# A change to a kernel

A Trainium2 kernel in raw Bass. Each change is traced through the code before it is run; then its result is given, and at the end why.

## The inputs

From the reference program:

~~~python
D_MODEL = 1024
BATCH = 1
SEQ = 256
DEPTH = 1
HG_HEADS = 4
HG_DK = 128
HG_DV = 128
HG_KEY_WIDTH = HG_HEADS * HG_DK
HG_WIDTH = HG_HEADS * HG_DV
HG_CHUNK = 64
MB_HEADS = 8
MB_DH = 64
MB_WIDTH = MB_HEADS * MB_DH
MB_BLOCK = 256
MB_TOPK = 3
MB_QCHUNK = 16
REL_BUCKETS = 32
REL_MAX_DIST = 128
N_GROUPS = 4
EXPERTS_PER_GROUP = 8
N_EXPERTS = N_GROUPS * EXPERTS_PER_GROUP
TOP_K = 2
EXPERT_HIDDEN = 512
MOE_BLOCK = 128
DN_ALPHA = (2.0 * DEPTH) ** 0.25
DN_BETA = (8.0 * DEPTH) ** -0.25
NORM_EPS = 1e-5
IN_SIZES = (HG_KEY_WIDTH, HG_KEY_WIDTH, HG_WIDTH, HG_WIDTH, MB_WIDTH, MB_WIDTH, MB_WIDTH, D_MODEL, D_MODEL)
IN_COLS = sum(IN_SIZES)
DEPTH_2 = 2
FOX_HEADS = 8
FOX_HEAD_DIM = 64
DIFF_HEADS = 4
DIFF_HEAD_DIM = 64
DIFF_V_DIM = 2 * DIFF_HEAD_DIM
FOX_WIDTH = FOX_HEADS * FOX_HEAD_DIM
DIFF_WIDTH = DIFF_HEADS * DIFF_V_DIM
MIX_WIDTH = FOX_WIDTH + DIFF_WIDTH
D_FF = 2816
Q_BLOCK = 128
ROPE_THETA = 10000.0
FFN_RES_WEIGHT = 0.5
IN_COLS_2 = int(sum(IN_SPLITS))
def setup_inputs(seed=0):
    out = dict(first_inputs(seed))
    for name, value in second_inputs(seed + 1).items():
        if name != "x":
            out[name + "_2"] = value
    return out
def setup_inputs(seed=0):
    import zlib
    import numpy as np
    out = dict(_drawn_inputs(seed))
    spreads = {}
    factors = {'lb_logits': 3.875,
     'hg_norm_g': 2.798,
     'rel_bias': 3.114,
     'b_group': 4.058,
     'b_expert': 4.35,
     'ffn1_norm_2': 4.287,
     'lambda_q1_2': 4.528,
     'diff_subln_2': 17.005,
     'ffn2_norm_2': 5.815,
     'final_norm_2': 7.493,
     'mix_norm_2': 2.973,
     'lambda_q2_2': 3.714,
     'lambda_k2_2': 3.305}
    for name, (base, spread) in spreads.items():
        noise = np.random.default_rng([zlib.crc32(name.encode()), seed]).standard_normal(out[name].shape)
        drawn = base * np.exp(spread * noise) if base else spread * noise
        out[name] = __import__('jax').numpy.asarray(drawn.astype(out[name].dtype))
    for name, factor in factors.items():
        out[name] = (out[name] * factor).astype(out[name].dtype)
    return out
~~~

## The kernel

This version passes the check below. Parts that the changes do not touch are left out, as marked.

~~~python
import math
from contextlib import ExitStack
import numpy as np
import concourse.bass as bass
from concourse import mybir
F32 = mybir.dt.float32
F32R = mybir.dt.float32r
I32 = mybir.dt.int32
ALU = mybir.AluOpType
ACT = mybir.ActivationFunctionType
AX = mybir.AxisListType
P = 128
T = 256
TT = T // P
D = 1024
KB = D // P
HG_HEADS = 4
SUB = 16
NSUB = T // SUB
MB_HEADS = 8
DH = 64
BUCKETS = 32
# ... lines 23 to 28 left out
LAYERS = 2
D_FF = 2816
CHUNKS = D_FF // P
EPS = 1e-5
ALPHA = 2.0 ** 0.25
NEG = -1e30
PER_SLOT = 24
SLOT = PER_SLOT * P
RING = 8
PLACES = (6, 7, 0, 1, 5)
HI_BUFS = 3
PART_A = 16
FIRST_RAW = 4
VCOLS = 256
V_SLOTS = 4
T_BLOCKS = 36
FIRST_SLOTS = 16 + 6
EXPERT_SLOTS = 4
MOE_SLOTS = EXPERTS * EXPERT_SLOTS
WIN = 32
PAIRED = 8
MIX_ORDER = ("d0", "d1", "v2", "d2", "d3", "f0", "f1", "v3", "f2", "f3", "v0", "v1")
WITH_FORGET = MIX_ORDER.index("v2")
FORGET_BANKS = (6, 7)
HEADS_AT = ("d0", "d1", "d2", "d3", "f0", "f1", "f2", "f3")
# ... lines 54 to 62 stand in the diff
ASSIGNED = T * TOP_K
ROUTER_AT = 8 * P
FIRST_UNITS = 22
LAYER_UNITS = len(MIX_ORDER)
LOCAL = T
SEEN = (slice(0, P), slice(P, 3 * P))
# ... lines 69 to 77 left out
    at, out = 0, {}
# ... lines 79 to 82 left out
PAIRS = KB // 2
# ... lines 84 to 87 left out
FIRST_V_UNIT = 9
# ... lines 89 to 109 left out
THIRDS = 3
FIRST_UNREAD = 8
THIRD = SLOT // THIRDS
FIRST_SPLIT = FIRST_SLOTS + 2 * (THIRDS - 1)
# ... lines 114 to 116 left out
        self.eng, self.sem, self.n = eng, sem, 0
# ... lines 118 to 131 left out
def program(nc, x_in, first_w, moe_w, layer_w, consts_in, late_in, iota_in, params_in, rows_in, b_v_in, out):
    ctx = ExitStack()
    with ctx:
        def sb(name, shape, dt=F32):
            return ctx.enter_context(nc.sbuf_tensor(name, shape, dt))
        def overlaid(name, shape, before, parts, after):
            with nc.sbuf_tensor(name, shape, F32) as first:
                pass
            if before:
                sb(f"{name}_before", [P, before])
            later = [sb(part, [P, *s], F32R) for part, s in parts.items()]
            if after:
                sb(f"{name}_after", [P, after])
            return first, *later
        sems = {}
        def S(name):
            if name not in sems:
                sems[name] = ctx.enter_context(nc.semaphore(name))
            return sems[name]
# ... lines 151 to 158 left out
        ring, lo_first, w_hi, lo_last = overlaid("ring", [P, RING, SLOT], 0, {
            "lo_first": (2, SLOT), "w_hi": (HI_BUFS, SLOT), "lo_last": (3, SLOT)}, 0)
        x_t = sb("x_t", [P, KB, T])
# ... lines 162 to 170 stand in the diff
        negb_tile = sb("negb", [P, 12])
# ... lines 172 to 177 left out
        band = sb("band", [P, 8, SUB])
        decays = sb("decays", [P, 2, 4 * NSUB])
# ... lines 180 to 190 stand in the diff
                n = math.prod(shape)
                v = area[:, at:at + n]
# ... lines 193 to 203 left out
        mq, mk, grow, bias = one["mq"], one["mk"], one["grow"], one["bias"]
# ... lines 205 to 210 left out
        bias_row = probs_t[0:8, 0, :, :].rearrange("p a t -> p (a t)")
# ... lines 212 to 225 left out
        counts_t = probs[0:EXPERTS, 2, :, :].rearrange("p a t -> p (a t)")
        three = carve({"qk": (16, T), "od": (4, T), "ncum": (T,), "ffn": (4, T),
# ... lines 228 to 239 stand in the diff
            return one["gates"][:, b, :] if b < 8 else one["gates_mid"][:, b - 8, :] if b < 12 else f_hg[:, b - 12, :]
# ... lines 241 to 279 left out
        def param(name, i, n=1, parts=P):
            at = p_at[name][0] + i
            return params[0:parts, at:at + n]
# ... lines 283 to 288 left out
        def norm_gain(value, b):
            if value > 3 * LAYERS:
                return param("final", b)
            return gain((value - 1) // 3, ("ffn1", "mix", "ffn2")[(value - 1) % 3], b)
        def lam_init(layer, i):
            at = c_at["lam_init"][0] + 2 * layer + i
            return consts[:, at:at + 1]
# ... lines 296 to 332 stand in the diff
        layer_full = [S(f"layer_full{i}") for i in range(len(PLACES))]
        moe_full = ring_full + [layer_full[i] for i in AREA_FULL]
# ... lines 335 to 341 left out
        ones, ident = const("ones"), const("ident")
        seen = probs[:, :, :, :].rearrange("p u j t -> p u (j t)")[:, :, 0:3 * P]
        seen_t = probs_t[:, :, :, :].rearrange("p u j t -> p u (j t)")[:, :, 0:3 * P]
        block = ctx.enter_context(nc.Block())
        @block.sync
        def _(sp):
# ... lines 348 to 396 left out
            for q in range(LAYERS * LAYER_SLOTS):
                at = q % len(PLACES)
                if q == len(PLACES) - 1:
# ... lines 400 to 406 stand in the diff
                    sp.wait_ge(S("qk_read"), PAIRED * layer + i + 1)
                    for b in range(P // 32):
                        to, of = slice(32 * b, 32 * b + 32), slice(32 * (b ^ 1), 32 * (b ^ 1) + 32)
                        sp.dma_start(partner[to, pair, :], qk[of, pair, :]).then_inc(partner_landed[i % 2], 16)
# ... lines 411 to 414 left out
            sp.wait_ge(S("stored"), 16 * PAIRS)
        @block.gpsimd
        def _(pool):
            own = Chain(pool, S("pool_own"))
# ... lines 419 to 432 stand in the diff
                    for unit in range(2 * (n % 2), 2 * (n % 2) + 2):
# ... lines 434 to 456 left out
            def front_folded(n):
                pool.wait_ge(S("x_updates"), PAIRS * (n - 1) + 2)
                pool.tensor_tensor(h_t[:, 0:2, :], x_t[:, 0:2, :], x_t[:, 2:4, :], ALU.add)\
                    .then_inc(S("x_by_pool"), 1)
# ... lines 461 to 469 stand in the diff
            pool.wait_ge(S("x_updates"), 3)
            own(pool.tensor_tensor(h_t[:, 0:2, :], h_t[:, 0:2, :], x_t[:, 4:6, :], ALU.add))
            pool.tensor_tensor(h_t[:, 0, :], h_t[:, 0, :], h_t[:, 1, :], ALU.add).then_inc(S("x_by_pool"), 1)
            pool.wait_ge(S("wide_done"), PAIRS)
# ... lines 474 to 500 left out
        def _(pe):
            def half(bank, i, parts=P):
                return ps[bank][0:parts, i * T:(i + 1) * T]
            def spread_factor(bank, n):
                pe.wait_ge(S("factor_ready"), n + 1)
                for j in range(TT):
                    m = pe.matmul(ps[bank][:, T + j * P:T + (j + 1) * P], r_tok[:, j:j + 1].to_broadcast([P, P]), ident,
                                  start=True, stop=True)
                m.then_inc(S("factor_spread"), 1)
# ... lines 510 to 907 left out
            combine(False, "wide_done")
# ... lines 909 to 915 stand in the diff
            def block_ready(value, k):
                pe.wait_ge(S("h_ready"), FIRST_H + KB * (value - 1) + k + 1)
            def swiglu(layer, f):
# ... lines 919 to 957 stand in the diff
                def evacuated(name):
                    if name[0] == "v":
                        pe.wait_ge(S("v_read"), V_SLOTS * (layer + 1) + VALUES_AT.index(name) + 1)
                    else:
                        pe.wait_ge(S("qk_read"), PAIRED * layer + HEADS_AT.index(name) + 1)
                def project(u):
                    q, bank = at + u, PROJECT_BANKS[u]
# ... lines 965 to 970 stand in the diff
                            block_ready(value, k)
                        if u == 1 and part == 1 and k == 0:
                            norm_sum(value)
                        first = part == k == 0 if u == 0 else k == 0
# ... lines 975 to 1139 left out
            for p in range(PAIRS):
# ... lines 1141 to 1150 stand in the diff
            def root(name, value, out_ap, in_ap, told):
# ... lines 1152 to 1339 left out
            with act.Fori(0, EXPERTS) as e:
# ... lines 1341 to 1343 left out
                with act.Fori(0, passes) as w:
# ... lines 1345 to 1355 left out
                    act.copy(y, ps[3][:, 0:T].rearrange("p (s n) -> p s n", s=2)).then_inc(S("y_ready"), 1)
            act.copy(lbs[:, 0:1], lbs[:, 4:5]).then_inc(S("moe_done"), 1)
            def hi_a(q):
                if q >= LAYERS * LAYER_SLOTS:
# ... lines 1360 to 1386 stand in the diff
            def table_for_root():
                act.activation(lbs[:, 1:2], lbs[:, 4:5], ACT.Sqrt)
# ... lines 1389 to 1399 stand in the diff
                    act.wait_ge(S("var_ready"), 4)
                    act.activation(stat[:, 0, :], stat[:, 1, :], ACT.Sqrt, bias=bias_mean, scale=1.0 / D)\
                        .then_inc(S("std_ready"), 1)
# ... lines 1403 to 1417 stand in the diff
                    m = act.activation(x_t[:, k, :], x_t[:, k, :], ACT.Identity, scale=param("ln2_g", k),
                                       bias=param("ln2_b", k))
                m.then_inc(S("x_updates"), 1)
            def mixer(layer):
# ... lines 1422 to 1428 stand in the diff
                        src = ps[FORGET_BANKS[j]][:, 0:VCOLS] if u == WITH_FORGET else \
# ... lines 1430 to 1448 left out
                def diff_squares(i):
                    act.wait_ge(S("pair_out"), PAIRED * layer + 2 * i + 2)
                    act.activation(sq[:, 2 * i:2 * i + 2, :], od[:, 2 * i:2 * i + 2, :], ACT.Square)\
# ... lines 1452 to 1459 stand in the diff
                hi_a(at + 4)
# ... lines 1461 to 1517 left out
            for k in range(KB):
                act.wait_ge(S("scaled"), 4 + k + 1)
                act.activation(h_hi[:, k, :], h_t[:, k, :], ACT.Identity, bias=first_bias[:, k:k + 1])\
                    .then_inc(S("h_hi_ready"), 1)
            for layer in range(LAYERS):
                swiglu(layer, 0)
# ... lines 1524 to 1532 stand in the diff
            own = Chain(dve, S("dve_own"))
            tt, ts, stt = dve.tensor_tensor, dve.tensor_scalar, dve.scalar_tensor_tensor
# ... lines 1535 to 1561 left out
            def split_lo(n):
                if n < 2:
                    for i in range(THIRDS):
                        dve.wait_ge(S("hi_a_ready"), first_split(n, i))
                        cols = slice(THIRD * i, THIRD * (i + 1))
                        tt(first_lo(n)[:, cols], first_raw(n)[:, cols], first_hi(n)[:, cols].bitcast(F32), ALU.subtract)\
                            .then_inc(S("lo_a_ready"), 1)
                    return
                dve.wait_ge(S("hi_a_ready"), first_split(n))
                cols = slice(0, first_width(n))
# ... lines 1572 to 1578 stand in the diff
                else:
                    m = stt(xb, pb, by, xb, ALU.mult, ALU.add)
                m.then_inc(S("x_updates"), 1)
# ... lines 1582 to 1584 left out
            def updated(value, of, by, banks=(4, 5, 6, 7)):
                update(of, 0, 1.0, by, banks)
                update(of, 1, 1.0, by, banks)
                tokens_lo(value, 0)
                tokens_lo(value, 1)
                update(of, 2, 1.0, by, banks)
                tokens_lo(value, 2)
                tokens_lo(value, 3)
# ... lines 1593 to 1601 stand in the diff
                dve.wait_ge(S("sq_folded"), 2 * value - 2)
                own(tt(sq[:, 0:2, :], sq[:, 0:2, :], sq[:, 4:6, :], ALU.add))
                tt(sq[:, 0, :], sq[:, 0, :], sq[:, 1, :], ALU.add).then_inc(S("sq_summed"), 1)
            def tokens_lo(value, k):
                dve.wait_ge(S("h_hi_ready"), FIRST_H + KB * (value - 1) + k + 1)
                if value == 1:
                    stt(h_lo[:, k, :], h_t[:, k, :], first_bias[:, k:k + 1], h_hi[:, k, :].bitcast(F32),
                        ALU.add, ALU.subtract).then_inc(S("h_ready"), 1)
                    return
                stt(h_lo[:, k, :], x_t[:, k, :], norm_gain(value, k), h_hi[:, k, :].bitcast(F32),
                    ALU.mult, ALU.subtract).then_inc(S("h_ready"), 1)
            def lo_a(q, cols=None):
                if q >= LAYERS * LAYER_SLOTS:
                    return
                cols = cols or a_part(q)
                dve.wait_ge(S("hi_a_ready"), FIRST_SPLIT + q + 1)
                m = tt(lo_of(q)[:, cols], ring[:, PLACES[q % len(PLACES)], cols], hi_of(q)[:, cols].bitcast(F32),
                       ALU.subtract)
# ... lines 1620 to 1628 stand in the diff
                dve.wait_ge(S("std_ready"), n + 1)
                dve.reciprocal(r_tok[:], r_tok[:]).then_inc(S("factor_ready"), 1)
                dve.wait_ge(S("factor_spread"), min(n, 3) + 1)
            def half_of(bank):
                return ps[bank][:, 0:T]
            def second_norm():
# ... lines 1635 to 1643 left out
                for i in range(2):
                    dve.wait_ge(S("sq_ready"), PAIRS + 2 * i + 2)
                    a, b = sq[:, 4 * i:4 * i + 2, :], sq[:, 4 * i + 2:4 * i + 4, :]
                    tt(h_t[:, 4 + 2 * i:6 + 2 * i, :], a, b, ALU.add).then_inc(S("folded"), 1)
                lo_a(0, slice(D, PART_A * P))
                dve.wait_ge(S("sum_ready"), 4)
# ... lines 1650 to 1656 stand in the diff
                        .then_inc(S("scaled"), 1)
                    if k >= 2:
                        tokens_lo(1, k - 2)
# ... lines 1660 to 1673 stand in the diff
                pair = x_t[:, 2 * p:2 * p + 2, :]
                tt(pair, pair, over(stat[:, 2, :], 2), ALU.mult).then_inc(S("scaled"), 1)
# ... lines 1676 to 1734 left out
            mask = const("band").rearrange("p (d t) -> p d t", d=SUB)
# ... lines 1736 to 1743 stand in the diff
# ... lines 1744 to 1811 left out
# ... lines 1812 to 1818 stand in the diff
# ... lines 1819 to 2011 left out
# ... lines 2012 to 2042 stand in the diff
                def evacuate(u):
                    dve.wait_ge(S("a_used"), sum(n % LAYER_SLOTS != FFN2_AT - 1 for n in range(at + u + 1)))
# ... lines 2045 to 2182 left out
                lo_a(at + 17)
# ... lines 2184 to 2200 stand in the diff
    t = np.arange(T)
    bucket = np.arange(T, dtype=np.int64)
    half = BUCKETS // 2
# ... lines 2204 to 2209 left out
    band = (np.arange(SUB)[None, None, :] == (idx % SUB)[:, None, None] + np.arange(SUB)[None, :, None])
# ... lines 2211 to 2232 left out
def sub_blocks(w):
    k, n = w.shape
    return w.reshape(k // P, P, n // P, P).transpose(1, 2, 0, 3)
def flat(*parts):
    return np.concatenate([p.reshape(P, -1) for p in parts], axis=1)
def slots(a, n):
    full = np.zeros((P, n * SLOT), np.float32)
    full[:, :a.shape[1]] = a
    return full.reshape(P, n, SLOT).transpose(1, 0, 2)
# ... lines 2242 to 2244 left out
        part = w[:, v * VCOLS:(v + 1) * VCOLS].reshape(KB, P, VCOLS).transpose(1, 0, 2)
# ... lines 2246 to 2249 left out
FORGET = slice(3 * MB_HEADS * DH, 3 * MB_HEADS * DH + 8)
def layouts(i):
    w, b = i["w_in"][0], i["b_in"][0]
    at = {}
    first = 0
    for name, n in (("q", 512), ("f", 512), ("v", 512), ("g", 512), ("mq", 512), ("mk", 512), ("mv", 512),
                    ("ga", 1024), ("gb", 1024)):
        at[name] = slice(first, first + n)
# ... lines 2258 to 2267 left out
    for e in range(EXPERTS):
        up = i["w_gate_up"][0, e].reshape(KB, P, 2, GROUP, P).transpose(1, 0, 3, 2, 4)
        down = i["w_down"][0, e].reshape(4, P, D).transpose(1, 0, 2)
        moe_w[4 * e:4 * e + 4] = slots(flat(up, down), 4)
    layer_w = np.empty((LAYERS * LAYER_SLOTS, P, SLOT), np.float32)
    for n in range(LAYERS):
# ... lines 2274 to 2282 stand in the diff
        heads = {"d": (sub_blocks(dq), sub_blocks(dk)), "f": (sub_blocks(fq), sub_blocks(fk))}
# ... lines 2284 to 2327 left out
~~~

## The check

Each version is built for the chip and then run in the instruction-level simulator with its race detector on. The run must end, and the outputs must be finite and agree with the reference within bounds. A version can fail by a data race, a semaphore race, a deadlock, NaN or inf, wrong values, a read of memory that it has not written, or a refusal by the build. The simulator fills memory that was never written with NaN and refuses most reads of bytes that still belong to an earlier tile.

## Change 1, to the kernel above

~~~diff
--- before.py
+++ after.py
@@ -54,9 +54,11 @@
 VALUES_AT = ("v2", "v3", "v0", "v1")
 PARTNERS_AFTER = {1: (0, 1), 3: (2,), 4: (3,)}
 MIX_SLOTS = len(MIX_ORDER) + 4
-MIX_AT = CHUNKS
+GU_SLOTS = -(-CHUNKS * 2 * KB // PER_SLOT)
+FFN_SLOTS = GU_SLOTS + KB
+MIX_AT = FFN_SLOTS
 FFN2_AT = MIX_AT + MIX_SLOTS
-LAYER_SLOTS = FFN2_AT + CHUNKS
+LAYER_SLOTS = FFN2_AT + FFN_SLOTS
 LAYER_AT = FIRST_SLOTS + MOE_SLOTS
 WINDOWS = T // WIN
 GROUP = P // WIN
@@ -162,9 +164,9 @@
         h_t = sb("h_t", [P, KB, T])
         sq = sb("sq", [P, KB, T])
         stat = sb("stat", [P, 4, T])
-        vtok = sb("vtok", [P, TT, D])
-        probs = sb("probs", [P, 4, TT, T])
-        probs_t = sb("probs_t", [P, 2, TT, T])
+        vtok, hid_vtok = overlaid("vtok", [P, TT, D], 0, {"hid_vtok": (4, 2, T)}, 0)
+        probs, hid_probs = overlaid("probs", [P, 4, TT, T], 0, {"hid_probs": (4, 2, T)}, 0)
+        probs_t, hid_probs_t = overlaid("probs_t", [P, 2, TT, T], 0, {"hid_probs_t": (2, 2, T)}, 0)
         small = sb("small", [P, 4, 4, TT])
         meta = sb("meta", [1, 2 * EXPERTS], I32)
         lbs = sb("lbs", [P, 24])
@@ -180,11 +182,12 @@
         r_tok = sb("r_tok", [P, TT])
         AREA = 13824
         SPLIT = 2 * (KB + 3) * T
-        area, hi_front, _, lo_front, hi_back, lo_back, _, h_hi, h_lo, hid_hi, hid_lo = overlaid(
+        area, hi_front, skip_front, lo_front, hi_back, lo_back, _, h_split, hid_own = overlaid(
             "area", [P, AREA], 0,
             {"hi_front": (4, T), "skip_front": (8, T), "lo_front": (4, T), "hi_back": (4, T), "lo_back": (4, T),
              "skip_back": (AREA - SPLIT - 24 * T,),
-             "h_hi": (KB, T), "h_lo": (KB, T), "hid_hi": (3, T), "hid_lo": (3, T)}, 0)
+             "h_split": (2, KB, T), "hid_own": (3, 2, T)}, 0)
+        h_hi, h_lo = h_split[:, 0], h_split[:, 1]
         def carve(sizes, limit=AREA):
             at, got = 0, {}
             for name, shape in sizes.items():
@@ -228,12 +231,13 @@
                        "late": (late_n,)}, AREA - SPLIT)
         qk, od, ncum = three["qk"], three["od"], three["ncum"]
         partner = h_t
-        gated, hidden = three["ffn"][:, 0:2, :], three["ffn"][:, 2:4, :]
+        gate_pair = three["ffn"].rearrange("p (n s) t -> p n s t", n=2)
         pair_t = (probs_t[:, :, :, :].rearrange("p u j t -> p u (j t)"),
                   three["ffn"].rearrange("p (u j) t -> p u (j t)", u=2))
         scratch = nc.dram_tensor("bias_rows_dram", [8, 2 * T], F32, kind="Internal").ap()
         copies = nc.dram_tensor("bias_copies_dram", [P, MB_HEADS * 2 * T], F32, kind="Internal").ap()
-        ps = [ctx.enter_context(nc.psum_tensor(f"bank{i}", [P, 512], F32)) for i in range(8)]
+        bank = ctx.enter_context(nc.psum_tensor("bank", [P, 8, 512], F32))
+        ps = [bank[:, i, :] for i in range(8)]
         ring_full = [S(f"ring_full{i}") for i in range(RING)]
         partner_landed = [S("even_partner_landed"), S("odd_partner_landed")]
         def gate_rows(b):
@@ -296,37 +300,74 @@
         def halves(bank):
             return ps[bank][:, :].rearrange("p (a t) -> p a t", a=2)
         MIXED_BANKS = (2, 3, 1, 0)
-        GATE_BANKS = ((0, 1, 2, 3), MIXED_BANKS)
+        GATE_BANKS = (4, 6, 0, 2)
+        FIRST_GATE_BANKS = (2, 0, 4, 6)
+        DOWN_BANKS = (0, 2, 4, 6)
+        FIRST_DOWN_BANKS = (4, 6, 0, 2)
         PROJECT_BANKS = (0, 1, 6, 0, 1, 0, 1, 0, 1, 0, 1, 0)
         def is_ffn(q):
             return not MIX_AT <= q % LAYER_SLOTS < FFN2_AT
-        def ends_update(q):
-            return q % LAYER_SLOTS in (CHUNKS - 1, FFN2_AT - 1, LAYER_SLOTS - 1)
-        def update_of(q):
-            return 3 + 3 * (q // LAYER_SLOTS) + (CHUNKS - 1, FFN2_AT - 1, LAYER_SLOTS - 1).index(q % LAYER_SLOTS)
-        def ffn_slots(q):
-            return sum(is_ffn(n) for n in range(q + 1))
+        def has_b(q):
+            n = q % LAYER_SLOTS
+            return is_ffn(q) and (n if n < MIX_AT else n - FFN2_AT) < GU_SLOTS - 1
+        def b_parts(q):
+            return sum(has_b(n) for n in range(q + 1))
+        def wide_before(value):
+            return PAIRS * (2 if value > 2 else value - 1) + PAIRS * sum(v % 3 == 1 for v in range(4, value))
         def a_part_used(eng, q):
             if q % LAYER_SLOTS == FFN2_AT - 1:
-                eng.wait_ge(S("wide_done"), PAIRS * update_of(q))
+                eng.wait_ge(S("wide_done"), wide_before(4 + 3 * (q // LAYER_SLOTS)) + PAIRS)
             else:
                 eng.wait_ge(S("a_used"), sum(n % LAYER_SLOTS != FFN2_AT - 1 for n in range(q + 1)))
         def slot_consumed(eng, q):
-            if not is_ffn(q):
+            if has_b(q):
+                eng.wait_ge(S("b_used"), b_parts(q))
+            else:
                 a_part_used(eng, q)
-            elif ends_update(q):
-                eng.wait_ge(S("wide_done"), PAIRS * update_of(q))
+        def gate_up_place(at, c, side, k):
+            slot, block = divmod(2 * KB * c + KB * side + k, PER_SLOT)
+            return at + slot, block * P
+        def chunk_done(eng, at, c):
+            q = at + c // 3 * 2 + (c % 3 > 0)
+            if c % 3 == 2:
+                eng.wait_ge(S("b_used"), b_parts(q))
             else:
-                eng.wait_ge(S("b_used"), sum(is_ffn(n) and not ends_update(n) for n in range(q + 1)))
+                a_part_used(eng, q)
+        def parts_of(at, c):
+            q = at + c // 3 * 2
+            return ((q, "a"),) if c % 3 == 0 else ((q, "b"), (q + 1, "a")) if c % 3 == 1 else ((q + 1, "b"),)
+        def hid_split(c):
+            at = 2 * c
+            for part in (hi_front, skip_front, lo_front, hi_back):
+                if at < part.shape[1]:
+                    return part[:, at:at + 2, :]
+                at -= part.shape[1]
+            if c < 14:
+                return hid_vtok[:, c - 10, :, :]
+            if c < 18:
+                return hid_probs[:, c - 14, :, :]
+            if c < 20:
+                return hid_probs_t[:, c - 18, :, :]
+            return hid_own[:, c - 20, :, :]
+        def slot_width(q):
+            n = q % LAYER_SLOTS
+            if is_ffn(q):
+                n = n if n < MIX_AT else n - FFN2_AT
+                return SLOT if n < GU_SLOTS - 1 else PART_A * P if n == GU_SLOTS - 1 else CHUNKS * P
+            return KB * (VCOLS + 8) if n == MIX_AT + WITH_FORGET else PART_A * P
+        def norm_bank(value):
+            return 4 if value % 3 == 2 else 2
         def lo_of(q):
             place = PLACES[q % len(PLACES)]
             return lo_first[:, place, :] if place < 2 else lo_last[:, place - 5, :]
         def hi_of(q):
             return w_hi[:, q % HI_BUFS, :]
-        part_a, part_b = slice(0, PART_A * P), slice(PART_A * P, SLOT)
-        values_forget = slice(0, KB * (VCOLS + 8))
         def a_part(q):
-            return values_forget if q % LAYER_SLOTS == MIX_AT + WITH_FORGET else part_a
+            n = q % LAYER_SLOTS
+            odd = has_b(q) and (n if n < MIX_AT else n - FFN2_AT) % 2
+            return slice(0, KB * P if odd else PART_A * P if has_b(q) else slot_width(q))
+        def b_part(q):
+            return slice(a_part(q).stop, SLOT)
         EXPERT_SLOT_USED = ("expert_slot0_used", "expert_slot1_used", "expert_slot2_used", "down_done")
         def settled(eng):
             eng.sem_inc(S("waits_passed"), 1)
@@ -400,7 +441,8 @@
                     sp.wait_ge(S("moe_done"), 1)
                 elif q >= len(PLACES):
                     slot_consumed(sp, q - len(PLACES))
-                sp.dma_start(ring[:, PLACES[at], :], layer_w[q]).then_inc(layer_full[at], 16)
+                cols = slice(0, slot_width(q))
+                sp.dma_start(ring[:, PLACES[at], cols], layer_w[q][:, cols]).then_inc(layer_full[at], 16)
                 layer, n = divmod(q - len(PLACES), LAYER_SLOTS)
                 for i in PARTNERS_AFTER.get(n - MIX_AT, ()):
                     pair = slice(2 * i, 2 * i + 2)
@@ -419,14 +461,14 @@
             pool.memset(h_t[:], 0.0).then_inc(S("band_p_zero"), 1)
             own(pool.memset(bias_row[:, T:2 * T], NEG))
             pool.wait_ge(S("bias_row_ready"), 1)
-            pool.dma_start(scratch, bias_row).then_inc(S("bias_stored"), 16)
-            pool.wait_ge(S("bias_stored"), 16)
+            pool.dma_start(scratch, bias_row).then_inc(S("bias_moved"), 16)
+            pool.wait_ge(S("bias_moved"), 16)
             rows_of = MB_HEADS * 2 * T
             pool.dma_start(copies, bass.AP(tensor=scratch.tensor, offset=0, ap=[[0, P], [1, rows_of]]))\
-                .then_inc(S("bias_copied"), 16)
-            pool.wait_ge(S("bias_copied"), 16)
+                .then_inc(S("bias_moved"), 16)
+            pool.wait_ge(S("bias_moved"), 2 * 16)
             src = bass.AP(tensor=copies.tensor, offset=P - 1, ap=[[rows_of - 1, P], [2 * T, MB_HEADS], [1, LOCAL]])
-            pool.dma_start(bias, src).then_inc(S("bias_loaded"), 16)
+            pool.dma_start(bias, src).then_inc(S("bias_moved"), 16)
             def attention():
                 for n in range(MB_HEADS // 2):
                     pool.wait_ge(S("recip_ready"), n + 1)
@@ -461,9 +503,9 @@
             def scaled(layer, f):
                 for c in range(CHUNKS):
                     n = CHUNKS * (2 * layer + f) + c
-                    pool.wait_ge(S("silu_done"), n + 1)
-                    sg = gated[:, n % 2, :]
-                    pool.tensor_tensor(sg, sg, stat[:, 3, :], ALU.mult).then_inc(S("silu_scaled"), 1)
+                    pool.wait_ge(S("gate_scaled"), n + 1)
+                    up = gate_pair[:, n % 2, 1, :]
+                    pool.tensor_tensor(up, up, stat[:, 3, :], ALU.mult).then_inc(S("up_scaled"), 1)
             attention()
             pool.wait_ge(S("x_updates"), 2)
             own(pool.tensor_tensor(h_t[:, 0:2, :], x_t[:, 0:2, :], x_t[:, 2:4, :], ALU.add))
@@ -909,7 +951,7 @@
             second_norm_sums()
             def norm_sum(value):
                 pe.wait_ge(S("sq_summed"), value - 1)
-                pe.matmul(half(4, 0), ones, sq[:, 0, :], start=True, stop=True).then_inc(S("sum_ready"), 1)
+                pe.matmul(half(norm_bank(value), 0), ones, sq[:, 0, :], start=True, stop=True).then_inc(S("sum_ready"), 1)
             def weight_product(out_ap, q, at, b_hi, b_lo, start, stop, **flags):
                 return product(out_ap, hi_of(q)[:, at:at + P], lo_of(q)[:, at:at + P], b_hi, b_lo,
                                start, stop, **flags)
@@ -919,39 +961,55 @@
                 at = LAYER_SLOTS * layer + FFN2_AT * f
                 first_chunk = CHUNKS * (2 * layer + f)
                 value = 3 * layer + 1 + 2 * f
+                gate_banks, down_banks = (FIRST_GATE_BANKS, FIRST_DOWN_BANKS) if value == 1 else (GATE_BANKS, DOWN_BANKS)
                 def gate_up(c):
-                    q, bank = at + c, GATE_BANKS[f][c % 4]
-                    pe.wait_ge(S("lo_a_ready"), FIRST_SPLIT + q + 1)
+                    first_bank = gate_banks[c % 4]
                     if c >= 4:
-                        pe.wait_ge(S("hid_made"), first_chunk + c - 3)
+                        pe.wait_ge(S("halves_summed"), first_chunk + c - 3)
+                    elif value > 1 and first_bank == norm_bank(value):
+                        pe.wait_ge(S("var_ready"), 3 + value)
+                    elif value == 1 and first_bank == 4:
+                        pe.wait_ge(S("var_ready"), 4)
+                    if c == 0 and layer and not f:
+                        block_ready(value, 5)
                     order = [(side, k) for side in range(2) for k in range(KB)]
                     for side, k in sorted(order, key=lambda n: n[1]) if c == 0 else order:
+                        q, at_block = gate_up_place(at, c, side, k)
+                        if k == 0 and (c % 3 == 1 or side == 0):
+                            if c % 3 == 2 or c % 3 == 1 and side == 0:
+                                pe.wait_ge(S("lo_b_ready"), b_parts(q))
+                            else:
+                                pe.wait_ge(S("lo_a_ready"), FIRST_SPLIT + q + 1)
                         if c == 0 and side == 0:
                             block_ready(value, k)
                         if value > 1 and c == 1 and side == 1 and k == 0:
                             norm_sum(value)
-                        m = weight_product(half(bank, side), q, (side * KB + k) * P, h_hi[:, k, :], h_lo[:, k, :],
-                                           start=side == k == 0, stop=k == KB - 1, skip_group_check=True)
+                        cols = slice(at_block, at_block + P)
+                        pe.matmul(halves(first_bank + side), hi_of(q)[:, cols], h_split[:, :, k, :],
+                                  start=k == 0, stop=False, skip_group_check=True)
+                        m = pe.matmul(half(first_bank + side, 0), lo_of(q)[:, cols], h_hi[:, k, :],
+                                      start=False, stop=k == KB - 1, skip_group_check=True)
+                        if c % 3 == 1 and side == 0 and k == KB - 1:
+                            m.then_inc(S("b_used"), 1)
+                    m.then_inc(S("b_used" if c % 3 == 2 else "a_used"), 1)
+                def down(j):
+                    q, to = at + GU_SLOTS + j, down_banks[j // 2] + j % 2
+                    pe.wait_ge(S("lo_a_ready"), FIRST_SPLIT + q + 1)
+                    last_in = max(c for c in range(CHUNKS) if gate_banks[c % 4] == down_banks[j // 2])
+                    pe.wait_ge(S("halves_summed"), first_chunk + last_in + 1)
+                    for c in range(CHUNKS):
+                        if j == 0:
+                            pe.wait_ge(S("hid_made"), first_chunk + c + 1)
+                        cols = slice(c * P, (c + 1) * P)
+                        pe.matmul(halves(to), hi_of(q)[:, cols], hid_split(c), start=c == 0, stop=False,
+                                  skip_group_check=True)
+                        m = pe.matmul(half(to, 0), lo_of(q)[:, cols], hid_split(c)[:, 0, :], start=False,
+                                      stop=c == CHUNKS - 1, skip_group_check=True)
                     m.then_inc(S("a_used"), 1)
-                def down(c):
-                    q, n = at + c, first_chunk + c
-                    pe.wait_ge(S("lo_b_ready"), ffn_slots(q))
-                    pe.wait_ge(S("hid_made"), n + 1)
-                    for j in range(KB):
-                        m = weight_product(half(4 + j // 2, j % 2), q, (2 * KB + j) * P, hid_hi[:, n % 3, :],
-                                           hid_lo[:, n % 3, :], start=c == 0 and j % 2 == 0, stop=c == CHUNKS - 1,
-                                           skip_group_check=True)
-                        if c == CHUNKS - 1 and j % 2:
-                            m.then_inc(S("wide_done"), 1)
-                    if c < CHUNKS - 1:
-                        m.then_inc(S("b_used"), 1)
-                gate_up(0)
-                gate_up(1)
-                for c in range(2, CHUNKS):
+                for c in range(CHUNKS):
                     gate_up(c)
-                    down(c - 2)
-                down(CHUNKS - 2)
-                down(CHUNKS - 1)
+                for j in range(KB):
+                    down(j)
             def mixer(layer):
                 at = LAYER_SLOTS * layer + MIX_AT
                 value = 3 * layer + 2
@@ -965,6 +1023,8 @@
                     pe.wait_ge(S("lo_a_ready"), FIRST_SPLIT + q + 1)
                     if bank in PROJECT_BANKS[:u]:
                         evacuated(MIX_ORDER[max(n for n in range(u) if PROJECT_BANKS[n] == bank)])
+                    if u == 0:
+                        block_ready(value, 5)
                     order = [(part, k) for part in range(2) for k in range(KB)]
                     for part, k in sorted(order, key=lambda n: n[1]) if u == 0 else order:
                         if u == 0 and part == 0:
@@ -1141,10 +1201,10 @@
                 pe.wait_ge(S("sq_ready"), PAIRS * (1 + 3 * LAYERS) + p + 1)
                 for k in (2 * p, 2 * p + 1):
                     for j in range(TT):
-                        last = pe.matmul(ps[4][:, j:j + 1], sq[:, k, j * P:(j + 1) * P], ones[:, 0:1],
+                        last = pe.matmul(ps[0][:, j:j + 1], sq[:, k, j * P:(j + 1) * P], ones[:, 0:1],
                                          start=k == j == 0, stop=k == KB - 1, skip_group_check=True)
             last.then_inc(S("sum_ready"), 1)
-            spread_factor(4, 3)
+            spread_factor(0, 3)
         @block.scalar
         def _(act):
             own = Chain(act, S("act_own"))
@@ -1360,27 +1420,34 @@
                     return
                 act.wait_ge(layer_full[q % len(PLACES)], 16 * (LAYER_FULL[q % len(PLACES)] + q // len(PLACES) + 1))
                 if q >= HI_BUFS:
-                    a_part_used(act, q - HI_BUFS)
+                    slot_consumed(act, q - HI_BUFS)
                 cols = a_part(q)
                 act.copy(hi_of(q)[:, cols], ring[:, PLACES[q % len(PLACES)], cols]).then_inc(S("hi_a_ready"), 1)
             def hi_b(q):
-                if q >= HI_BUFS and is_ffn(q - HI_BUFS):
-                    slot_consumed(act, q - HI_BUFS)
-                act.copy(hi_of(q)[:, part_b], ring[:, PLACES[q % len(PLACES)], part_b]).then_inc(S("hi_b_ready"), 1)
+                if has_b(q):
+                    cols = b_part(q)
+                    act.copy(hi_of(q)[:, cols], ring[:, PLACES[q % len(PLACES)], cols]).then_inc(S("hi_b_ready"), 1)
+            def hi_parts(at, c):
+                for q, part in parts_of(at, c):
+                    if part == "a":
+                        hi_a(q)
+                    else:
+                        hi_b(q)
             def square(p):
                 pair = slice(2 * p, 2 * p + 2)
                 act.activation(sq[:, pair, :], x_t[:, pair, :], ACT.Square).then_inc(S("sq_ready"), 1)
-            def tokens_hi(value, q_before):
+            def pair_hi(value, p):
+                act.wait_ge(S("x_updates"), PAIRS * (1 + value) + p + 1)
+                for k in (2 * p, 2 * p + 1):
+                    act.activation(h_hi[:, k, :], x_t[:, k, :], ACT.Copy, scale=norm_gain(value, k))\
+                        .then_inc(S("h_hi_ready"), 1)
+                square(p)
+            def mixed_tokens_hi(value, q_before):
                 for p in range(PAIRS):
                     act.wait_ge(S("x_updates"), PAIRS * (1 + value) + p + 1)
-                    if p == 0 and q_before % LAYER_SLOTS != FFN2_AT - 1:
-                        a_part_used(act, q_before)
                     if p == PAIRS - 1:
                         a_part_used(act, q_before)
-                    for k in (2 * p, 2 * p + 1):
-                        act.activation(h_hi[:, k, :], x_t[:, k, :], ACT.Copy, scale=norm_gain(value, k))\
-                            .then_inc(S("h_hi_ready"), 1)
-                    square(p)
+                    pair_hi(value, p)
             def norm_root(value, function):
                 root("var_ready", 3 + value, stat[:, 0, :], stat[:, 1, :], "std_ready")
                 act.activation(lbs[:, 1:2], lbs[:, 4:5], function)
@@ -1389,11 +1456,21 @@
             def swiglu(layer, f):
                 at = LAYER_SLOTS * layer + FFN2_AT * f
                 value = 3 * layer + 1 + 2 * f
-                if at:
-                    tokens_hi(value, at - 1)
+                def copy_halves(c):
+                    n = CHUNKS * (2 * layer + f) + c
+                    first_bank = (GATE_BANKS if at else FIRST_GATE_BANKS)[c % 4]
+                    chunk_done(act, at, c)
+                    if n >= 2:
+                        act.wait_ge(S("hid_made"), n - 1)
+                    act.copy(gate_pair[:, n % 2], bank[:, first_bank:first_bank + 2, T:2 * T])\
+                        .then_inc(S("halves_copied"), 1)
+                if f:
+                    mixed_tokens_hi(value, at - 1)
                     table_for_root()
+                if f or not at:
+                    hi_b(at)
+                    hi_b(at + 1)
                 hi_a(at + 2)
-                hi_b(at)
                 if at:
                     norm_root(value, ACT.Silu)
                 else:
@@ -1403,15 +1480,30 @@
                     act.activation(lbs[:, 1:2], lbs[:, 4:5], ACT.Silu)
                 for c in range(CHUNKS):
                     n = CHUNKS * (2 * layer + f) + c
+                    copy_halves(c)
                     act.wait_ge(S("gate_scaled"), n + 1)
-                    sg = gated[:, n % 2, :]
+                    sg = gate_pair[:, n % 2, 0, :]
                     act.activation(sg, sg, ACT.Silu).then_inc(S("silu_done"), 1)
-                    if c:
-                        hi_a(at + c + 2)
-                    if c < CHUNKS - 1:
-                        hi_b(at + c + 1)
+                    if c + 4 < CHUNKS:
+                        hi_parts(at, c + 4)
+                    elif c != CHUNKS - 3:
+                        hi_a(at + GU_SLOTS + (0, 0, 1, 2)[c + 4 - CHUNKS])
                     if not at and RESIDUAL_AT <= c < RESIDUAL_AT + PAIRS:
                         second_norm_made(c - RESIDUAL_AT)
+                if value < 3 * LAYERS:
+                    table_for_root()
+                for j in range(KB):
+                    if j < KB - 1:
+                        hi_a(at + GU_SLOTS + 3 + j)
+                        if f and j >= KB - 3:
+                            hi_b(at + GU_SLOTS + 3 + j)
+                    if j % 2:
+                        p = j // 2
+                        if value < 3 * LAYERS:
+                            pair_hi(value + 1, p)
+                        else:
+                            act.wait_ge(S("x_updates"), PAIRS * (2 + 3 * LAYERS) + p + 1)
+                            square(p)
             def second_norm_made(p):
                 act.wait_ge(S("scaled"), 4 + KB + p + 1)
                 for k in (2 * p, 2 * p + 1):
@@ -1422,7 +1514,7 @@
                 at = LAYER_SLOTS * layer + MIX_AT
                 value = 3 * layer + 2
                 def evacuate(u):
-                    slot_at = sum(is_ffn(n) or n % LAYER_SLOTS != FFN2_AT - 1 for n in range(at + u + 1))
+                    slot_at = sum(n % LAYER_SLOTS != FFN2_AT - 1 for n in range(at + u + 1))
                     act.wait_ge(S("a_used"), slot_at)
                     i = int(MIX_ORDER[u][1])
                     for j in range(TT):
@@ -1452,8 +1544,6 @@
                         .then_inc(S("od_sq_ready"), 1)
                 def mixed_hi(lo, hi):
                     act.copy(h_hi[:, lo:hi, :], h_t[:, lo:hi, :]).then_inc(S("mix_hi_ready"), 1)
-                tokens_hi(value, at - 1)
-                table_for_root()
                 hi_a(at + 2)
                 norm_root(value, ACT.Exp)
                 hi_a(at + 3)
@@ -1524,9 +1614,6 @@
                 mixer(layer)
                 swiglu(layer, 1)
             table_for_root()
-            for p in range(PAIRS):
-                act.wait_ge(S("x_updates"), PAIRS * (2 + 3 * LAYERS) + p + 1)
-                square(p)
             root("var_ready", 4 + 3 * LAYERS, r_tok[:], r_tok[:], "std_ready")
         @block.vector
         def _(dve):
@@ -1572,7 +1659,7 @@
                 tt(first_lo(n)[:, cols], first_raw(n)[:, cols], first_hi(n)[:, cols].bitcast(F32), ALU.subtract)\
                     .then_inc(S("lo_a_ready"), 1)
             def update(value, p, x_by, by, banks=(4, 5, 6, 7)):
-                dve.wait_ge(S("wide_done"), PAIRS * (value - 1) + p + 1)
+                dve.wait_ge(S("wide_done"), wide_before(value) + p + 1)
                 xb, pb = x_t[:, 2 * p:2 * p + 2, :], halves(banks[p])
                 if by == 1.0:
                     m = stt(xb, xb, x_by, pb, ALU.mult, ALU.add)
@@ -1593,9 +1680,16 @@
                 update(of, 3, 1.0, by, banks)
                 for k in range(4, KB):
                     tokens_lo(value, k)
+            def ffn_update(value, at, p):
+                a_part_used(dve, at + GU_SLOTS + 2 * p + 1)
+                first_bank = (DOWN_BANKS if at else FIRST_DOWN_BANKS)[p]
+                xb = x_t[:, 2 * p:2 * p + 2, :]
+                own(stt(xb, bank[:, first_bank:first_bank + 2, 0:T], 0.5, xb, ALU.mult, ALU.add))
+                stt(xb, bank[:, first_bank:first_bank + 2, T:2 * T], 0.5, xb, ALU.mult, ALU.add)\
+                    .then_inc(S("x_updates"), 1)
             def rms_factor(value):
                 dve.wait_ge(S("sum_ready"), 4 + value)
-                ts(stat[:, 1, :], ps[4][:, 0:T], 1.0 / D, EPS, ALU.mult, ALU.add).then_inc(S("var_ready"), 1)
+                ts(stat[:, 1, :], half_of(norm_bank(value)), 1.0 / D, EPS, ALU.mult, ALU.add).then_inc(S("var_ready"), 1)
                 dve.wait_ge(S("std_ready"), 3 + value)
                 return dve.reciprocal(stat[:, 3, :], stat[:, 0, :])
             def squares_summed(value):
@@ -1620,9 +1714,17 @@
                 if cols.stop == a_part(q).stop:
                     m.then_inc(S("lo_a_ready"), 1)
             def lo_b(q):
-                dve.wait_ge(S("hi_b_ready"), ffn_slots(q))
-                tt(lo_of(q)[:, part_b], ring[:, PLACES[q % len(PLACES)], part_b], hi_of(q)[:, part_b].bitcast(F32),
-                   ALU.subtract).then_inc(S("lo_b_ready"), 1)
+                if has_b(q):
+                    cols = b_part(q)
+                    dve.wait_ge(S("hi_b_ready"), b_parts(q))
+                    tt(lo_of(q)[:, cols], ring[:, PLACES[q % len(PLACES)], cols], hi_of(q)[:, cols].bitcast(F32),
+                       ALU.subtract).then_inc(S("lo_b_ready"), 1)
+            def lo_parts(at, c):
+                for q, part in parts_of(at, c):
+                    if part == "a":
+                        lo_a(q)
+                    else:
+                        lo_b(q)
             def factor_of_tokens(bank, sums, n):
                 dve.wait_ge(S("sum_ready"), sums)
                 ts(r_tok[:], ps[bank][:, 0:TT], 1.0 / D, EPS, ALU.mult, ALU.add).then_inc(S("var_ready"), 1)
@@ -1650,7 +1752,7 @@
                 ts(r_tok[:], ps[1][:, 0:TT], 1.0 / D, EPS, ALU.mult, ALU.add).then_inc(S("var_ready"), 1)
                 dve.wait_ge(S("std_ready"), 3)
                 dve.reciprocal(r_tok[:], r_tok[:]).then_inc(S("factor_ready"), 1)
-                lo_a(1, slice(0, D))
+                lo_a(1)
                 dve.wait_ge(S("factor_spread"), 3)
                 for k in range(KB):
                     stt(h_t[:, k, :], x_t[:, k, :], gain_first[:, k:k + 1], ps[1][:, T:2 * T], ALU.mult, ALU.mult)\
@@ -1660,14 +1762,14 @@
                 own.mark(dve.tensor_copy(stat[:, 2, :], ps[1][:, T:2 * T]))
                 tokens_lo(1, KB - 2)
                 tokens_lo(1, KB - 1)
-                lo_a(1, slice(D, PART_A * P))
+                lo_b(0)
             def first_factor():
                 dve.wait_ge(S("sum_ready"), 5)
                 own(ts(bias_mean, ps[6][:, 0:1], 1.0 / D, EPS, ALU.mult, ALU.add))
                 own(tt(stat[:, 1, :], stat[:, 2, :], half_of(4), ALU.mult))
                 own(stt(stat[:, 1, :], half_of(5), 2.0, stat[:, 1, :], ALU.mult, ALU.add))
                 tt(stat[:, 1, :], stat[:, 1, :], stat[:, 2, :], ALU.mult).then_inc(S("var_ready"), 1)
-                lo_a(2)
+                lo_b(1)
                 dve.wait_ge(S("std_ready"), 4)
                 own(dve.reciprocal(stat[:, 3, :], stat[:, 0, :]))
             def residual_scaled(p):
@@ -1736,8 +1838,7 @@
             def band_spread():
                 dve.wait_ge(S("band_turned"), 1)
                 turned = ps[4][:, 0:T].rearrange("p (j h d) -> p h j d", j=TT, h=4)[:, :, :, 0:SUB]
-                dve.tensor_copy(band[:].rearrange("p (h j) d -> p h j d", h=4), turned).then_inc(S("band_copied"), 1)
-                dve.wait_ge(S("band_copied"), 1)
+                own(dve.tensor_copy(band[:].rearrange("p (h j) d -> p h j d", h=4), turned))
                 own(tt(wide, over(band[:], SUB, 3), over(mask, 8, 1), ALU.mult))
                 own(dve.tensor_reduce(band[:], wide.rearrange("p n d t -> p n t d"), AX.X, ALU.add))
             def intra():
@@ -1812,7 +1913,7 @@
             lag(7)
             lag(8)
             split_lo(7)
-            dve.wait_ge(S("bias_loaded"), 16)
+            dve.wait_ge(S("bias_moved"), 3 * 16)
             scores_in(0)
             lag(9)
             lag(10)
@@ -2012,31 +2113,53 @@
             def swiglu(layer, f):
                 at = LAYER_SLOTS * layer + FFN2_AT * f
                 value = 3 * layer + 1 + 2 * f
+                if f:
+                    lo_b(at)
                 if at:
                     squares_summed(value)
-                    lo_a(at + 2)
+                    if f:
+                        lo_b(at + 1)
                     own(rms_factor(value))
                 else:
                     first_factor()
                 for c in range(CHUNKS):
-                    n, bank = CHUNKS * (2 * layer + f) + c, GATE_BANKS[f][c % 4]
-                    dve.wait_ge(S("a_used"), sum(i % LAYER_SLOTS != FFN2_AT - 1 for i in range(at + c + 1)))
-                    sg, hid = gated[:, n % 2, :], hidden[:, n % 2, :]
-                    tt(sg, ps[bank][:, 0:T], stat[:, 3, :], ALU.mult).then_inc(S("gate_scaled"), 1)
+                    n = CHUNKS * (2 * layer + f) + c
+                    first_bank = (GATE_BANKS if at else FIRST_GATE_BANKS)[c % 4]
+                    dve.wait_ge(S("halves_copied"), n + 1)
+                    both, sg, hid = gate_pair[:, n % 2], gate_pair[:, n % 2, 0, :], gate_pair[:, n % 2, 1, :]
+                    tt(both, bank[:, first_bank:first_bank + 2, 0:T], both, ALU.add).then_inc(S("halves_summed"), 1)
+                    dve.wait_ge(S("halves_summed"), n + 1)
+                    tt(sg, sg, stat[:, 3, :], ALU.mult).then_inc(S("gate_scaled"), 1)
                     if f == 0 and c == 4:
                         layer_constants(layer)
-                    lo_b(at + c)
-                    dve.wait_ge(S("silu_scaled"), n + 1)
-                    own(tt(hid, sg, ps[bank][:, T:2 * T], ALU.mult))
-                    own(dve.tensor_copy(hid_hi[:, n % 3, :], hid))
-                    tt(hid_lo[:, n % 3, :], hid, hid_hi[:, n % 3, :].bitcast(F32), ALU.subtract)\
-                        .then_inc(S("hid_made"), 1)
-                    if c:
-                        lo_a(at + c + 2)
+                    if c + 3 < CHUNKS:
+                        lo_parts(at, c + 3)
+                    elif c != CHUNKS - 2:
+                        lo_a(at + GU_SLOTS + (0, 0, 1)[c + 3 - CHUNKS])
+                    dve.wait_ge(S("silu_done"), n + 1)
+                    dve.wait_ge(S("up_scaled"), n + 1)
+                    own(tt(hid, sg, hid, ALU.mult))
+                    hid_hi, hid_lo = hid_split(c)[:, 0, :], hid_split(c)[:, 1, :]
+                    own(dve.tensor_copy(hid_hi, hid))
+                    tt(hid_lo, hid, hid_hi.bitcast(F32), ALU.subtract).then_inc(S("hid_made"), 1)
                     if not at and RESIDUAL_AT <= c < RESIDUAL_AT + PAIRS:
                         residual_scaled(c - RESIDUAL_AT)
                 if not at:
                     dve.wait_ge(S("x_updates"), 3 * PAIRS)
+                for j in range(KB):
+                    p = j // 2
+                    if j % 2:
+                        ffn_update(value + 2, at, p)
+                    if j < KB - 2:
+                        lo_a(at + GU_SLOTS + 2 + j)
+                    if j == KB - 2:
+                        for q in (at + FFN_SLOTS, at + FFN_SLOTS + 1):
+                            lo_a(q)
+                            if f and q < LAYERS * LAYER_SLOTS:
+                                lo_b(q)
+                    if j % 2 and value < 3 * LAYERS:
+                        tokens_lo(value + 1, 2 * p)
+                        tokens_lo(value + 1, 2 * p + 1)
             def mixer(layer):
                 at = LAYER_SLOTS * layer + MIX_AT
                 value = 3 * layer + 2
@@ -2184,17 +2307,12 @@
             dve.wait_ge(S("late_loaded"), 16)
             for layer in range(LAYERS):
                 swiglu(layer, 0)
-                updated(3 * layer + 2, 3 + 3 * layer, 0.5)
                 mixer(layer)
                 updated(3 * layer + 3, 4 + 3 * layer, 1.0, MIXED_BANKS)
                 swiglu(layer, 1)
-                if layer < LAYERS - 1:
-                    updated(3 * layer + 4, 5 + 3 * layer, 0.5)
-            for p in range(PAIRS):
-                update(2 + 3 * LAYERS, p, 1.0, 0.5)
-            factor_of_tokens(4, 4 + 3 * LAYERS + 1, 3 + 3 * LAYERS)
+            factor_of_tokens(0, 4 + 3 * LAYERS + 1, 3 + 3 * LAYERS)
             for k in range(KB):
-                stt(h_t[:, k, :], x_t[:, k, :], param("final", k), ps[4][:, T:2 * T], ALU.mult, ALU.mult)\
+                stt(h_t[:, k, :], x_t[:, k, :], param("final", k), ps[0][:, T:2 * T], ALU.mult, ALU.mult)\
                     .then_inc(S("h_made"), 1)
 def constant_tables():
     idx = np.arange(P)
@@ -2274,9 +2392,11 @@
         at_n = n * LAYER_SLOTS
         for first, name in ((0, "ffn1"), (FFN2_AT, "ffn2")):
             gu, down = i[f"{name}_w_gate_up_2"][n], i[f"{name}_w_down_2"][n]
-            gate, up = sub_blocks(gu[:, :D_FF]), sub_blocks(gu[:, D_FF:])
-            for c in range(CHUNKS):
-                layer_w[at_n + first + c] = flat(gate[:, c], up[:, c], down[c * P:(c + 1) * P])
+            gate_up = np.stack([sub_blocks(gu[:, :D_FF]), sub_blocks(gu[:, D_FF:])], axis=2)
+            layer_w[at_n + first:at_n + first + GU_SLOTS] = slots(flat(gate_up), GU_SLOTS)
+            by_block = down.reshape(CHUNKS, P, KB, P).transpose(1, 2, 0, 3)
+            for j in range(KB):
+                layer_w[at_n + first + GU_SLOTS + j] = slots(flat(by_block[:, j]), 1)[0]
         w2 = i["w_in_2"][n]
         fq, fk, fv, _, dq, dk, dv = np.split(w2, np.cumsum([512, 512, 512, 8, 512, 512]), axis=1)
         v = token_major(np.concatenate([fv, dv], axis=1))
~~~

### Trace

1. Hunks in order.
 - Constants: GU_SLOTS = ceil(22·16/24) = 15, FFN_SLOTS = 23, MIX_AT = 23, FFN2_AT = 39, LAYER_SLOTS = 62, so 124 layer slots.
 - Buffers: `vtok`, `probs`, `probs_t` gain F32R overlays; `h_split` and `hid_own` replace h_hi/h_lo/hid_hi/hid_lo; `gate_pair` views "ffn"; PSUM becomes one `bank` tensor.
 - Helpers: gate/down banks, `has_b`, `b_parts`, `wide_before`, `hid_split`, `slot_width`, `a_part`/`b_part`, `norm_bank`.
 - sync: partial slot loads. Pool: one `bias_moved` semaphore; `scaled` multiplies up by the factor.
 - PE: gate/up halves, then eight down blocks; mixer waits block 5; final sums go to bank 0.
 - Act: `hi_a`, `hi_b`, `pair_hi`, `copy_halves`, a closing j loop.
 - DVE: `ffn_update`, `lo_b`, `lo_parts`, `band_spread` through `own`, a closing j loop.
 - Host: new weight layout.

2. Slot arithmetic. Chunk 0 is blocks 0–15 of slot 0 (part a). Chunk 1 gate is slot 0 blocks 16–23 (b), and its up is slot 1 blocks 0–7 (a). Chunk 2 is slot 1 blocks 8–23 (b). Chunk 21 is slot 14 blocks 0–15, and slot 14 has no b. `a_part` gives 16 blocks for even slots and 8 for odd ones, which agrees. The host stacks gate then up per chunk, so the layout agrees. PE increments `b_used` after chunk 1's gate and after chunk 2, and `a_used` after chunk 0 and chunk 1's up: one per part, in `b_parts` order. Closed.

3. `hid_split`: c = 0,1 hi_front; 2–5 skip_front; 6,7 lo_front; 8,9 hi_back; 10–13 vtok (4·2·256 = 2048 = 2·1024); 14–17 probs; 18,19 probs_t; 20,21 hid_own. Front use ends at 20T = 5120, and "ffn" begins at 16T+4T+T = 21T, so no overlap. Is the later mixer write to vtok ordered after the down reads? `evacuate` waits `a_used` of a later projection, and PE matmuls complete in program order according to the Trainium skill's TensorE page. Closed.

4. `bias_moved`: each DMA is waited (16, then 32) before the next; DVE waits 48. Only the third can complete the last sixteen. Closed. `band_copied` becomes `own(...)`; Chain's body is left out, but the same form serves dependent pairs already.

5. PSUM in the gate loop. Value 1 uses pairs 2/3, 0/1, 4/5, 6/7. `first_factor` reads banks 4, 5, 6 before `var_ready` 4, which c = 2 awaits; c = 3 follows in PE order. Act copies columns T:2T and signals `halves_copied`; DVE reads 0:T only after it; PE reuses the pair after `halves_summed` n+1. No two engines meet on one bank.

6. Bank handovers. Value 4 begins on banks 4/5, last read by update p = 2 of the preceding DOWN_BANKS; `block_ready(value, 5)` follows that update on DVE. The mixer's u = 0 takes bank 0, which FIRST_DOWN_BANKS gives to p = 2; `block_ready(value, 5)` covers it. For f = 1, norm_bank is 2 and c = 3 waits `var_ready` 3+value. The final sums use bank 0 after squares that need p = 3. Closed.

7. `wide_before`: only mixers now increment `wide_done` after the first two sets. It gives 0 and 4 for values 1 and 2, then 8 for value 4 and 12 for value 7. `a_part_used(FFN2_AT-1)` asks 12 and 16. Consistent.

8. gate_pair[n%2]: act's copy n waits `hid_made` n-1, so chunk n-2 is finished with it. Pool and act start after `gate_scaled`; DVE multiplies after both `silu_done` and `up_scaled`. Pool touches SBUF only. Closed.

9. Split order, layer 0, f = 0. Act: hi_b(0), hi_b(1), hi_a(2); c = 0 gives chunk 4 (2b, 3a), with hi_a(3) waiting `b_used` of slot 0; c = 17 gives 14a; c = 18, 20, 21 give slots 15, 16, 17; the j loop gives 18..24. DVE: c = 18 gives 14a, c = 19 and 21 give 15 and 16, the j loop 17..22, then 23 and 24. Every part comes once, in order. At j = 1 act's hi_a(at+19) needs down 1 only, then `pair_hi` needs p = 0 from DVE, which needs down 1: no cycle.

10. Where is the end of the slots guarded? `hi_a` begins `if q >= LAYERS * LAYER_SLOTS:` and returns. `lo_a` does likewise, and DVE calls `lo_b(q)` under `if f and q < LAYERS * LAYER_SLOTS`. Act has `if f and j >= KB - 3:` then `hi_b(at + GU_SLOTS + 3 + j)`, and `hi_b` tests only `if has_b(q):`.

11. Layer 0, f = 1: at = 39, j = 5 gives q = 62. hi_a(62) waits `slot_consumed(59)`, so hi_b(62) inherits a safe buffer. Layer 1, f = 1: at = 101, j = 5 gives q = 124. hi_a(124) returns with no wait. has_b(124): 124 % 62 = 0, is_ffn true, 0 < 14, hence true. The copy is issued.

12. What it touches: `hi_of(124)` is `w_hi[:, 1]`, columns 2048:3072. Slot 121 also has 121 % 3 = 1; it is 101+15+5, down block j = 5, of width 22·128 = 2816. PE reads `hi_of(121)[:, c*P:(c+1)*P]` for c = 16..21 in columns 2048:2816. Those bytes are overwritten by act with contents of ring place 5.

13. Does another wait order them? Act's previous step is hi_a(123) at j = 4, which waits `slot_consumed(120)`, that is down 4's `a_used`. The preceding `square(1)` waits p = 1, that is down 3. Nothing waits for down 5 before the copy; the p = 2 wait stands after it in the loop. PE down 5 waits only `lo_a_ready` for 121 and `halves_summed`. So act's write and PE's read of w_hi[1] are unordered. DVE's lo_a(121), at its j = 3, reads the same columns; down 4 needs only lo_a(120), so that read is not ordered against the copy either.

14. It repeats at j = 6: hi_b(125) writes w_hi[:, 2] columns 2048:3072, the buffer of slot 122 (down 6), after a wait on x_updates p = 2, which covers only down 5. Down 6 can be reading then. The extra `hi_b_ready` increments meet no later wait.

15. Weighing. Parts, banks and counts close for the earlier three feed-forwards. The last one has two unguarded act copies into hi buffers of down slots still to be read, with no ordering on any schedule. The unordered access is met first by a detector. The forecast is a data race in SBUF on w_hi near the end of the last feed-forward.

Verdict before the run: it fails with a data race (chance of passing: 4 in 100).

### Result

The version failed with a data race.

~~~text
RaceCondition: Single-core race (core 0)
WRITE(w_hi) without proper synchronization with prior op READ(w_hi) which is DVE instruction #1523, but this WRITE is only synchronized with DVE instructions through #1522.
Prior Instruction I-14225 : DVE TensorTensor wait:S[hi_a_ready]>=148 out=[dt.float32r@lo_last_set+6144:[[9216, 128], [1, 2816]]] in=[dt.float32@ring_set+21504:[[24576, 128], [1, 2816]], dt.float32@w_hi_set+3072:[[9216, 128], [1, 2816]]] op=AluOpType.subtract  update:S[lo_a_ready]++1
Current Instruction I-11664 : ACT TensorCopy out=[dt.float32r@w_hi_set+5120:[[9216, 128], [1, 1024]]] in=[dt.float32@ring_set+17408:[[24576, 128], [1, 1024]]]  update:S[hi_b_ready]++1
~~~

## Trying a fix

Steps 10 to 13 found this. ACT I-11664 is `hi_b(124)`: w_hi+5120, 1024 columns, no wait. DVE I-14225 is `lo_a(121)`: w_hi+3072, 2816 columns, `hi_a_ready` 148 = 26+122. A bound inside `hi_b` cures this and step 14's `hi_b(125)`.

~~~diff
--- before.py
+++ after.py
@@ -1425,5 +1425,5 @@
                 act.copy(hi_of(q)[:, cols], ring[:, PLACES[q % len(PLACES)], cols]).then_inc(S("hi_a_ready"), 1)
             def hi_b(q):
-                if has_b(q):
+                if q < LAYERS * LAYER_SLOTS and has_b(q):
                     cols = b_part(q)
                     act.copy(hi_of(q)[:, cols], ring[:, PLACES[q % len(PLACES)], cols]).then_inc(S("hi_b_ready"), 1)
~~~

Only the copies for slots 124 and 125 vanish; both lie past the 124 layer slots. DVE already skips their `lo_b`, and no printed wait counts their `hi_b_ready` increments, so no count falls short. Slots 62 and 63 keep their b parts. Buffers do not change. The remaining risk is a second fault hidden behind this late one, in the closing squares, the bank 0 sums or the final values. Chance of passing: 88 in 100.

The patched version passed the check.

The pass shows that the check meets no other fault once both copies past slot 123 are gone. The message names only the first of them, and the bound was not tried on one copy alone. The patched version was not run on a chip. The bound cures the fault: it removes the stray writes, adds no wait and gives up no overlap or part of the change. The same bound could stand at the call, beside `if f and j >= KB - 3:`; that place was not tested.

## Why change 1 failed

The rule comes from the code: a write to a hi buffer needs a wait on the readers of the slot three before, and in the new version only `hi_a` supplies it, past its end test. Before the change `hi_b` waited itself where the slot three before was a feed-forward one, and was called only for slots inside its own feed-forward. A chip could be harmed too: the Trainium skill's architecture page says engines synchronize only through semaphores.

The trace in hindsight. The forecast was right. Steps 10 to 13 decided it, and step 13 names the very DVE read that the message reports.

Step 6 is false at "after squares that need p = 3": the sums wait `sq_ready` with `p + 1`, so the first needs p = 0 only. Bank 0 is still safe, since the update for p = 0 is its last reader.

Step 14 is false at "columns 2048:3072": slot 125 is odd within its layer, so `b_part` gives 1024:3072. Its point holds: the copy lacks an order after down 6. The patched version issues neither copy.

Step 4 rested on the left-out body of `Chain`. The pass settles that and the other closed doubts for the simulator only.

To carry over. When a split step is divided into two helpers that prefetch past the current phase, check each helper for the end-of-schedule test in the last layer. Where one helper returns early, check which wait the other was relying on.
